# A change to a kernel

A Trainium2 kernel in raw Bass. Each change is traced through the code before it is run; then its result is given, and at the end why.

## The inputs

From the reference program:

~~~python
D_MODEL = 2048
BATCH = 1
SEQ = 256
DEPTH = 2
CHUNK = 64
N_A = DEPTH // 2
N_B = DEPTH - N_A
POOL_WINDOWS = (2, 4, 8, 16)
N_POOL_GROUPS = len(POOL_WINDOWS)
POOL_GC = D_MODEL // N_POOL_GROUPS
HEAD_DIM = 64
N_HEADS = D_MODEL // HEAD_DIM
KV_HEADS = N_HEADS // 8
GROUP = N_HEADS // KV_HEADS
WINDOW = 128
WIN_CHUNKS = WINDOW // CHUNK
ROT_DIM = HEAD_DIM // 4
ROPE_THETA = 500000.0
D_FF = ((8 * D_MODEL // 3 + 255) // 256) * 256
EPS = 1e-5
NEG = -1e30
kernel_name = "yoco_pool_swa_sink_hybrid"
_drawn_inputs = setup_inputs
def setup_inputs(seed: int = 0) -> dict:
    key = jax.random.key(seed)
    ks = jax.random.split(key, 16)
    f32 = jnp.float32
    D, F = D_MODEL, D_FF
    nrm = lambda k, shape, fan: jax.random.normal(k, shape, f32) * (fan ** -0.5)
    gain = lambda k, shape: 1.0 + 0.02 * jax.random.normal(k, shape, f32)
    return {
        "x": jax.random.normal(ks[0], (BATCH, SEQ, D), f32),
        "pool_norm": gain(ks[1], (N_A, D)),
        "pool_w": nrm(ks[2], (N_A, N_POOL_GROUPS, POOL_GC, POOL_GC), POOL_GC),
        "pool_b": 0.02 * jax.random.normal(ks[3], (N_A, N_POOL_GROUPS, POOL_GC), f32),
        "pool_scale": 0.5 + 0.1 * jax.random.normal(ks[4], (N_A, D), f32),
        "kv_norm": gain(ks[5], (D,)),
        "w_kv": nrm(ks[6], (D, 2 * KV_HEADS * HEAD_DIM), D),
        "attn_norm": gain(ks[7], (N_B, D)),
        "w_q": nrm(ks[8], (N_B, D, N_HEADS * HEAD_DIM), D),
        "sinks": jax.random.normal(ks[9], (N_B, N_HEADS), f32),
        "w_o": nrm(ks[10], (N_B, N_HEADS * HEAD_DIM, D), N_HEADS * HEAD_DIM),
        "ffn_norm": gain(ks[11], (DEPTH, D)),
        "w_gate": nrm(ks[12], (DEPTH, D, F), D),
        "w_up": nrm(ks[13], (DEPTH, D, F), D),
        "w_down": nrm(ks[14], (DEPTH, F, D), F),
        "final_norm": gain(ks[15], (D,)),
    }
def setup_inputs(seed=0):
    import zlib
    import numpy as np
    out = dict(_drawn_inputs(seed))
    spreads = {}
    factors = {'pool_norm': 5.41,
     'pool_b': 4.382,
     'kv_norm': 8.0,
     'attn_norm': 8.0,
     'sinks': 8.0,
     'ffn_norm': 2.925,
     'final_norm': 2.751}
    for name, (base, spread) in spreads.items():
        noise = np.random.default_rng([zlib.crc32(name.encode()), seed]).standard_normal(out[name].shape)
        drawn = base * np.exp(spread * noise) if base else spread * noise
        out[name] = __import__('jax').numpy.asarray(drawn.astype(out[name].dtype))
    for name, factor in factors.items():
        out[name] = (out[name] * factor).astype(out[name].dtype)
    return out
~~~

## The kernel

This version passes the check below. Parts that the changes do not touch are left out, as marked.

~~~python
from contextlib import ExitStack
from dataclasses import dataclass
import numpy as np
import concourse.bass as bass
from concourse import mybir
F32 = mybir.dt.float32
F32R = mybir.dt.float32r
ALU = mybir.AluOpType
ACT = mybir.ActivationFunctionType
AX_X = mybir.AxisListType.X
P = 128
D = 2048
S = 256
F = 5632
C = 512
T = S // P
KD = D // P
KF = F // P
NBLK = D // C
NFB = F // C
WINDOWS = (2, 4, 8, 16)
CHUNK = 64
NCH = S // CHUNK
DH = 64
GROUPS = 4
HPG = 8
PAIRS = HPG // 2
ROT = DH // 4
THETA = 500000.0
EPS = 1e-5
SCALE = DH ** -0.5
BANDW = P + max(WINDOWS)
RING = 4
LOADS_D = [(4 * i, 2, 2) for i in range(KD // 4)]
LOADS_F = [(4 * i, 2, 2) for i in range(8)] + [(32 + 3 * i, 2, 1) for i in range(4)]
def units_of(loads):
    out = []
    for k0, a, b in loads:
        out += [(k0, a, 0), (k0 + a, b, a * C)]
    return out
UNITS_D = units_of(LOADS_D)
UNITS_F = units_of(LOADS_F)
UD, UF = len(UNITS_D), len(UNITS_F)
SUM_TURNS = NFB - 2
SUM_UNITS = 19
# ... lines 46 to 52 stand in the diff
    block: int
    k0: int
    nth: int
    ready: int
    first: int
@dataclass
class Unit:
    pair: int
    form: str
    n_set: int
# ... lines 63 to 68 stand in the diff
class DownPlan:
    def __init__(self, sets, order):
        self.units, self.loads = [], []
        before = [-16 + 2 * (slot + 4) + 2 for slot in range(RING)]
        count = [0] * RING
        where = []
        for pair, text in enumerate(order):
            own = [(KF - 4 * sets[pair]) // 2] * 2
            assert text.count("s") == len(FORMS) * sets[pair] and [text.count("0"), text.count("1")] == own
            sums, k0 = 0, [4 * sets[pair]] * 2
            for mark in text:
                if mark == "s":
                    where.append((pair, FORMS[sums % len(FORMS)], sums // len(FORMS), None, None))
                    sums += 1
                else:
                    where.append((pair, "own", None, int(mark), k0[int(mark)]))
                    k0[int(mark)] += 2
        self.last_sum = [max(n for n, w in enumerate(where) if w[0] == p and w[1] != "own") for p in range(2)]
        self.end = [max(n for n, w in enumerate(where) if w[0] == p) + 1 for p in range(2)]
        needs = {}
        for n, (pair, form, n_set, m, k) in enumerate(where):
            if form == "own":
                needs.setdefault((pair, "own", m, k // 4 * 4), []).append(n)
            else:
                for slot in range(2):
                    needs.setdefault((pair, "sum", slot, 4 * n_set), []).append(n)
        tails = [[key for key in sorted(needs, key=lambda key: needs[key][0])
                  if key[0] == p and key[1] == "own" and needs[key][0] > self.last_sum[p]] for p in range(2)]
        turn = 0
        slots, loads = {}, {}
        for key in sorted(needs, key=lambda key: (needs[key][0], key[2])):
            pair, kind, m, k = key
            if kind == "sum":
                slot, block = m, 2 * pair + m
            else:
                block = 2 * pair + m
                if key in tails[pair]:
                    slot = (tails[pair].index(key) - len(tails[pair])) % RING
                else:
                    slot = 2 + turn % 2
                    turn += 1
            count[slot] += 1
            loads[key] = Load(slot, block, k, count[slot], before[slot], needs[key][0])
            self.loads.append(loads[key])
# ... lines 113 to 118 stand in the diff
        for n, (pair, form, n_set, m, k) in enumerate(where):
            if form == "own":
                dst = [(pair, m, t) for t in range(T)]
            else:
                dst = [(pair, {"B21": (0, 0), "T4": (0, 1), "B22": (1, 0)}.get(form, form))]
                dst = [(pair, *d[1]) if isinstance(d[1], tuple) else d for d in dst]
            banks.append(dst)
            for d in dst:
                opened.setdefault(d, n)
                closed[d] = n
# ... lines 129 to 139 stand in the diff
class Lap:
    n: object
    layers: int
    downs: int = 0
    def __add__(self, k):
        return Lap(self.n + k, self.layers, self.downs)
    def units(self, i=0):
        more = (SUM_UNITS - 16) * SUM_TURNS * self.layers + (len(DOWN[0].units) - 4 * UF) * self.downs
        return 8 * self.n + (more + i)
    def loads(self, slot):
        more = (-1 if slot < 2 else 1) * SUM_TURNS * self.layers + (DOWN[0].count[slot] - 4 * UF // 8) * self.downs
        return self.n + more
LAP_POOL = Lap(0, 0)
LAP_GU = [Lap(1, 0), Lap(44, 1, 1)]
LAP_GU_END = [Lap(21, 1), Lap(64, 2, 1)]
LAP_DOWN = [Lap(23, 1), Lap(66, 2, 1)]
LAP_KV = Lap(35, 1, 1)
LAP_Q = Lap(36, 1, 1)
LAP_O = Lap(40, 1, 1)
SUM_ORDER = ["B11", ("gate", 2), ("gate", 3), "B21", ("gate", 4), "T1", ("gate", 5), ("gate", 6), ("gate", 7), "T2",
             ("up", 2), "T3", "T4", ("up", 3), "B22", ("up", 4), ("up", 5), ("up", 6), ("up", 7)]
AT = {u: n for n, u in enumerate(SUM_ORDER)}
LOADED = {("gate", 2): (2, 1), ("gate", 4): (3, 1), ("gate", 6): (2, 2),
          ("up", 2): (3, 2), ("up", 4): (2, 3), ("up", 6): (3, 3)}
P1, P5, P6, P7 = 4, 5, 6, 7
JOB_GU = [4, 39]
JOB_DOWN = [26, 61]
JOB_KV = 30
JOB_Q = 31
JOB_O = 35
FILL_POOL, HI_POOL = 0, 0
FILL_DOWN, HI_DOWN = 4, 4
# ... lines 172 to 182 left out
def trunk(nc, x, pool_w, pool_rows, pool_scale, w_kv, w_q, w_o, w_gate, w_up, w_down, final_norm,
# ... lines 184 to 193 left out
    with ExitStack() as ctx:
# ... lines 195 to 273 left out
        acc = ctx.enter_context(nc.psum_tensor("acc", [P, 8, C], F32))
# ... lines 275 to 278 left out
        raw_in = [sem(f"raw_in{i}") for i in range(RING)]
        hi_ready = sem("hi_ready")
        unit_ready = sem("unit_ready")
        unit_used = sem("unit_used")
        job_out = sem("job_out")
# ... lines 284 to 298 left out
        pair_step = sem("pair_step")
# ... lines 300 to 326 left out
        band_ready = sem("band_ready")
        band0_in = sem("band0_in")
        half_in = sem("half_in")
        ident_ready = sem("ident_ready")
        consts_ready = sem("consts_ready")
        mix_full = sem("mix_full")
        mix_hi = sem("mix_hi")
        mix_free = sem("mix_free")
        ysc_done = sem("ysc_done")
        rope_step = sem("rope_step")
        kv_ready = sem("kv_ready")
        q_ready = sem("q_ready")
        s_full = sem("s_full")
        s_half = sem("s_half")
        stat = sem("stat")
        sinkd_ready = sem("sinkd_ready")
        p_exp = sem("p_exp")
        den_step = sem("den_step")
        p_norm = sem("p_norm")
        tile0_done = sem("tile0_done")
        half0_done = sem("half0_done")
        last_step = sem("last_step")
        res_ready = sem("res_ready")
        res_ready1 = sem("res_ready1")
        res_ready2 = sem("res_ready2")
        out_done = sem("out_done")
        def turn_lap(l, j):
            return LAP_GU[l] if j == 0 else LAP_GU_END[l]
        def sum_units(l, j):
            return SUM_UNITS * j + ((LAP_GU[l] + 2).units() - SUM_UNITS)
        def sum_loads(l, j, slot, n):
            each = 1 if slot < 2 else 3
            return each * j + ((LAP_GU[l] + 2).loads(slot) - each + n)
        def out_after(l, b):
            plan = DOWN[l]
            end = plan.block_end[b // 2][b % 2]
            return max(end + 4, plan.last_sum[b // 2] + 8) if b % 2 == 0 else end + 3
        SET_AT = [10 + 3 * n for n in range(4)]
        def sets_before(l, pair):
            return sum(DOWN_SETS[0]) * l + (DOWN_SETS[l][0] if pair else 0)
        def pair_bank(pair, t):
            return acc[:, bass.ds(2 * pair + t, 1), :].rearrange("p a n -> p (a n)")
        block = ctx.enter_context(nc.Block())
        @block.sync
        def _(sp):
            for t in range(T):
                for half in range(2):
                    cols = slice(half * D // 2, (half + 1) * D // 2)
                    sp.dma_start(h[:, t, cols], x_v[:, t, cols]).then_inc(x_in[2 * t + half], 16)
                if t == 0:
                    sp.dma_start(band[:, 0:1, :], bands[:, 0:1, :]).then_inc(band0_in, 16)
            sp.dma_start(gains[:, :, :], gain_cols).then_inc(gains_in, 16)
            def load(lap, i, w, k0, tiles, col):
                ready = lap.units(2 * i - 2 * RING + 2)
                if not isinstance(ready, int) or ready > 0:
                    sp.wait_ge(unit_ready, ready)
                slot = i % RING
                sp.dma_start(raw[:, slot, 0:tiles * C].rearrange("p (k n) -> p k n", k=tiles),
                             w[:, k0:k0 + tiles, bass.ds(col, C)]).then_inc(raw_in[slot], 16)
            def load_gate_up(l, j):
                for m, w in enumerate((gate_v[l], up_v[l])):
                    for i, (k0, a, b) in enumerate(LOADS_D):
                        load(turn_lap(l, j), 4 * m + i, w, k0, a + b, j * C)
            def load_sum_turn(l, j):
                before = sum_units(l, j)
                for slot, w, i, ready in ((0, gate_v[l], 0, -SUM_UNITS + AT["T4"] + 1),
                                          (1, up_v[l], 0, -SUM_UNITS + AT["B22"] + 1),
                                          (2, gate_v[l], 1, -SUM_UNITS + AT["up", 5] + 1),
                                          (3, gate_v[l], 2, 0),
                                          (2, gate_v[l], 3, AT["gate", 3] + 1),
                                          (3, up_v[l], 1, AT["gate", 5] + 1),
                                          (2, up_v[l], 2, AT["gate", 7] + 1),
                                          (3, up_v[l], 3, AT["up", 3] + 1)):
                    sp.wait_ge(unit_ready, before + ready)
                    sp.dma_start(raw[:, slot, :].rearrange("p (k n) -> p k n", k=4),
                                 w[:, 4 * i:4 * i + 4, bass.ds(j * C, C)]).then_inc(raw_in[slot], 16)
            def load_down(l):
                for one in DOWN[l].loads:
                    sp.wait_ge(unit_ready, LAP_DOWN[l].units(one.ready))
                    sp.dma_start(raw[:, one.slot, :].rearrange("p (k n) -> p k n", k=4),
                                 down_v[l][:, one.k0:one.k0 + 4, one.block * C:(one.block + 1) * C]
                                 ).then_inc(raw_in[one.slot], 16)
            sp.dma_start(raw[:, 0, 0:2 * C].rearrange("p (k n) -> p k n", k=2),
                         pool_v[0][:, 0:2, :]).then_inc(raw_in[0], 16)
# ... lines 411 to 413 left out
            for g in range(1, NBLK):
                load(LAP_POOL, g, pool_v[g], 0, 4, 0)
# ... lines 416 to 425 left out
            for i, (k0, a, c) in enumerate(LOADS_D):
                load(LAP_KV, i, kv_v, k0, a + c, 0)
            with sp.Fori(0, GROUPS) as g:
                for i, (k0, a, c) in enumerate(LOADS_D):
                    load(LAP_Q + g, i, q_v, k0, a + c, g * C)
            for n in range(0, 16, 2):
                job, i = O_FIRST[n]
                load(LAP_O, n // 2, o_v, 2 * i, 4, job * C)
            with sp.Fori(2, NBLK) as b:
                for i, (k0, a, c) in enumerate(LOADS_D):
                    load(LAP_O + b, i, o_v, k0, a + c, b * C)
# ... lines 437 to 450 left out
        def _(ac):
            def round_hi(lap, i, tiles, off, gain=None, k0=0, shift=0):
                if i % 2 == 0:
                    ac.wait_ge(raw_in[(i // 2) % RING], 16 * (lap.loads((i // 2) % RING) + i // 8 + 1))
                used = lap.units(i - RING + 1 + shift)
                if not isinstance(used, int) or used > 0:
                    ac.wait_ge(unit_used, used)
                slot = raw[:, (i // 2) % RING, off:off + tiles * C]
                if gain is None:
                    nc.scalar.activation(w_hi[:, i % RING, 0:tiles * C], slot, ACT.Copy).then_inc(hi_ready, 1)
                    return
                for kk in range(tiles):
                    last = nc.scalar.activation(w_hi[:, i % RING, kk * C:(kk + 1) * C],
                                                slot[:, kk * C:(kk + 1) * C], ACT.Copy,
# ... lines 465 to 510 left out
            def squares(job, c, blk, src=hblk):
                ac.wait_ge(job_out, job + 1)
# ... lines 513 to 524 left out
            def gate_out(l, j):
                job = JOB_GU[l] + 2 * j
                ac.wait_ge(unit_used, turn_lap(l, j).units(UD))
# ... lines 528 to 533 left out
                last.then_inc(job_out, 1)
# ... lines 535 to 560 left out
            def sum_turn(l, j):
                before = sum_units(l, j)
                for n, unit in enumerate(SUM_ORDER):
                    done = {0: -2, 1: -1, 2: 0, 3: 0}.get(n, n - RING + 1)
                    ac.wait_ge(unit_used, before + done)
                    if unit in HALF:
                        slot, off = HALF[unit]
                        if unit == "B11":
                            ac.wait_ge(raw_in[0], 16 * sum_loads(l, j, 0, 1))
                        elif unit == "B22":
                            ac.wait_ge(raw_in[1], 16 * sum_loads(l, j, 1, 1))
                        elif unit != "B21":
                            ac.wait_ge(t_sum, 4 * j + (4 * SUM_TURNS * l - 4 + int(unit[1])))
                    else:
                        first_of = (unit[0], unit[1] // 2 * 2)
                        slot, nth = LOADED[first_of]
                        off = UNITS_D[unit[1]][2]
                        if unit == first_of:
                            ac.wait_ge(raw_in[slot], 16 * sum_loads(l, j, slot, nth))
                    nc.scalar.activation(w_hi[:, n % RING, :], raw[:, slot, off:off + 2 * C],
# ... lines 581 to 586 left out
                    if n == 10:
                        ac.wait_ge(job_out, 2 * j + JOB_GU[l])
# ... lines 589 to 592 left out
                last.then_inc(job_out, 1)
            def gate_up(l, j, first):
                lap = turn_lap(l, j)
                for i in range(2 * UD):
                    k0, tiles, off = UNITS_D[i % UD]
                    round_hi(lap, i, tiles, off, shift=1 if not first and i < SUM_UNITS % RING else 0)
                    if first and l == 0:
# ... lines 600 to 606 left out
                    if first and l == 1 and i == 5:
                        turn_hi(FILL_O + 1, xT_hi, 12, G_FFN1)
                        squares(JOB_O + 3, 3, BLK_O + 3)
                    if first and i == 7:
                        root(2 + 2 * l)
                    if not first and 4 <= i < 12:
                        quad_move(l, j - 1, i - 4)
                    if not first and i == 13:
                        act_hi(l, j - 1)
                    if i == 10:
                        gate_out(l, j)
                    if first and i == 14:
                        ac.wait_ge(s_step, 5 * (l + 1))
                        nc.scalar.activation(s_hi[:, :, :, :], s_f[:, :, :, :], ACT.Copy).then_inc(s_rounded, 1)
            def down(l):
                plan, before = DOWN[l], LAP_DOWN[l].units()
                for n, unit in enumerate(plan.units):
                    ac.wait_ge(unit_used, before + n - RING + 1)
                    if n == unit.load.first or unit.form == "B22":
                        ac.wait_ge(raw_in[unit.load.slot], 16 * (LAP_DOWN[l].loads(unit.load.slot) + unit.load.nth))
                    if unit.form[0] == "T":
                        ac.wait_ge(d_sum, 4 * (sets_before(l, unit.pair) + unit.n_set) + int(unit.form[1]))
                    nc.scalar.activation(w_hi[:, n % RING, :], raw[:, unit.load.slot, unit.off:unit.off + 2 * C],
                                         ACT.Copy).then_inc(hi_ready, 1)
                    if n == 8:
                        act_hi(l, NFB - 1)
                    if n in SET_AT and SET_AT.index(n) < max(DOWN_SETS[l]):
                        m = SET_AT.index(n)
                        c = max(DOWN_SETS[0]) * l + m
                        ac.wait_ge(d_step, 5 * (c + 1))
                        nc.scalar.activation(d_hi[l][m][:, :, :, :], d_f[l][m][:, :, :, :], ACT.Copy).then_inc(d_rounded, 1)
                    for p in range(2):
                        if n == plan.last_sum[p] + 3:
                            ac.wait_ge(unit_used, before + plan.last_sum[p] + 1)
                            if p == 0:
                                ac.wait_ge(d_ready, max(DOWN_SETS[0]) * l + max(DOWN_SETS[l]))
                            elif l == 0:
                                ac.wait_ge(xt_full, 2)
                                ac.wait_ge(h_stored, BLK_DOWN[0] + 2)
                            else:
                                ac.wait_ge(pair_step, 8 * (2 * l + p))
                            nc.scalar.activation(hblk[:, 0, :], acc[:, P1, :], ACT.Copy).then_inc(d_copied, 1)
                        if l == 1 and p == 1 and n == plan.last_sum[p] + 4:
                            nc.scalar.dma_start(gfin[:, :], final_norm.partition_broadcast(P)).then_inc(gfin_in, 16)
                    for b in range(NBLK - 1):
                        if n == out_after(l, b) + 2:
                            cols = slice(b * C, (b + 1) * C)
                            squares(JOB_DOWN[l] + b, b, BLK_DOWN[l] + b, hblk if l == 0 else h[:, :, cols])
                        if l == 0 and n == out_after(l, b) + 6:
                            x_hi_part(0, b)
            gate_up(0, 0, True)
            with ac.Fori(1, NFB - 1) as j:
                sum_turn(0, j)
            gate_up(0, NFB - 1, False)
            down(0)
            def exps(item):
                g, n = item // NCH, item % NCH
                keys = CHUNK if n == 0 else 2 * CHUNK
                e = n % 2
                ac.wait_ge(sinkd_ready, item + 1)
                if item >= 2:
                    before, half = (item - 2) // NCH, ((item - 2) % NCH) // 2
                    ac.wait_ge(t_full[e], FILL_G + FILL_Q * before + 1 + half + 1)
                nc.scalar.activation(esink[:, e, :], sinkd[:, e, :], ACT.Exp)
                for j in range(PAIRS):
                    last = nc.scalar.activation(prob[:, e, j, 0:keys],
                                                acc[:, WORK + e, j * P:j * P + keys], ACT.Exp,
                                                bias=nmax[:, e, j:j + 1], scale=SCALE,
                                                accum_out=rsum[:, e, j:j + 1])
                last.then_inc(p_exp, 1)
            def q_out(job, dst):
                pair = job % 2
                for t in range(T):
                    last = nc.scalar.activation(dst[:, t, :], acc[:, 2 * pair + t, :], ACT.Copy,
                                                scale=r[:, t:t + 1])
                last.then_inc(job_out, 1)
            def kv_out(job):
                pair = job % 2
                for t in range(T):
                    k_heads = acc[:, 2 * pair + t, 0:GROUPS * DH].rearrange("p (g d) -> p g d", g=GROUPS)
                    nc.scalar.activation(k_dup[:, t, :].rearrange("p (g a d) -> p g a d", g=GROUPS, a=2),
                                         k_heads.unsqueeze(2).to_broadcast([P, GROUPS, 2, DH]), ACT.Copy,
# ... lines 689 to 691 left out
                last.then_inc(job_out, 1)
# ... lines 693 to 725 left out
            for i, (k0, tiles, off) in enumerate(UNITS_D):
                round_hi(LAP_KV, i, tiles, off, G_KV, k0)
                if i == 5:
                    turn_hi(FILL_DOWN, xT_hi, 12)
                    squares(JOB_DOWN[0] + 3, 3, BLK_DOWN[0] + 3)
                if i == 7:
                    root(3)
            for g in range(GROUPS):
                for i, (k0, tiles, off) in enumerate(UNITS_D):
                    round_hi(LAP_Q + g, i, tiles, off, G_ATTN, k0)
                    if i == 2:
                        ac.wait_ge(unit_used, (LAP_Q + g).units())
# ... lines 738 to 756 left out
            for n, (job, i) in enumerate(O_FIRST):
                k0, tiles, off = UNITS_D[i]
                round_hi(LAP_O, n, tiles, (n % 2) * 2 * C)
                if n == 2:
                    ac.wait_ge(unit_used, LAP_O.units())
# ... lines 762 to 767 left out
            for b in range(2, NBLK):
                for i, (k0, tiles, off) in enumerate(UNITS_D):
                    round_hi(LAP_O + b, i, tiles, off)
# ... lines 771 to 794 left out
        def _(ve):
            def split_lo(lap, i, tiles, off, gain=None, k0=0):
                ve.wait_ge(hi_ready, lap.units(i + 1))
                slot = raw[:, (i // 2) % RING, off:off + tiles * C]
                if gain is None:
                    nc.vector.tensor_tensor(w_lo[:, i % RING, 0:tiles * C], slot,
# ... lines 801 to 803 left out
                for kk in range(tiles):
                    last = nc.vector.scalar_tensor_tensor(
                        out=w_lo[:, i % RING, kk * C:(kk + 1) * C], in0=slot[:, kk * C:(kk + 1) * C],
# ... lines 807 to 831 left out
            def pool_out(g):
# ... lines 833 to 843 left out
                last.then_inc(job_out, 1)
# ... lines 845 to 869 left out
            def residual_out(pair, c, used, blk, fill=None, turned=0):
# ... lines 871 to 875 left out
                last.then_inc(job_out, 1)
# ... lines 877 to 882 left out
            def up_out(l, j):
                job = JOB_GU[l] + 2 * j + 1
                pair = (JOB_GU[l] + 1) % 2
                ve.wait_ge(unit_used, turn_lap(l, j).units(2 * UD))
                ve.wait_ge(job_out, job)
# ... lines 888 to 891 left out
                last.then_inc(job_out, 1)
# ... lines 893 to 928 left out
            def act_turn(l, j, pb):
                ve.wait_ge(job_out, JOB_GU[l] + 2 * j + 2)
# ... lines 931 to 936 left out
            def quad_turn(l, j, t):
                ve.wait_ge(job_out, JOB_GU[l] + 2 * j + 2)
# ... lines 939 to 961 left out
            def sum_turn(l, j):
# ... lines 963 to 965 left out
                halves = {name: raw[:, slot, off:off + 2 * C] for name, (slot, off) in HALF.items()}
                for n, unit in enumerate(SUM_ORDER):
# ... lines 968 to 970 left out
                    else:
                        off = UNITS_D[unit[1]][2]
                        src = raw[:, LOADED[unit[0], unit[1] // 2 * 2][0], off:off + 2 * C]
                    nc.vector.tensor_tensor(w_lo[:, n % RING, :], src, w_hi[:, n % RING, :].bitcast(F32),
                                            ALU.subtract).then_inc(unit_ready, 1)
                    if n == 0:
                        ve.wait_ge(raw_in[1], 16 * sum_loads(l, j, 1, 1))
# ... lines 978 to 1030 left out
            def common_out(l, j):
                ve.wait_ge(common_step, 4 * (SUM_TURNS * l + j))
                ve.wait_ge(job_out, JOB_GU[l] + 2 * j + 1)
# ... lines 1034 to 1037 left out
                last.then_inc(job_out, 1)
            def gate_up(l, j, first):
                lap = turn_lap(l, j)
                for i in range(2 * UD):
                    k0, tiles, off = UNITS_D[i % UD]
                    split_lo(lap, i, tiles, off)
                    if first and l == 1 and i == 0:
                        turn_lo(HI_O, xT_lo, xT_hi, 8, G_FFN1)
                    if first and l == 0:
# ... lines 1047 to 1052 left out
                    if first and l == 1:
                        if i == 2:
                            residual_out((JOB_O + 3) % 2, 3, LAP_GU[1].units(), BLK_O + 3, FILL_O)
                        if i == 5:
                            turn_lo(HI_O + 1, xT_lo, xT_hi, 12, G_FFN1)
                    if first and i == 6:
                        sum_up(3 if l == 0 else BLK_O + 3)
                    if first and i == 8:
                        invert(2 + 2 * l)
                        ve.wait_ge(r_ready, 3 + 2 * l)
                    if first and i == 12:
                        act_sums(l)
                    if first and i == 15:
                        act_sums_lo(l)
                    if not first and i == 2:
                        common_up(l, j - 1)
                        common_out(l, j - 1)
                    if not first and i in (3, 4):
                        quad_turn(l, j - 1, i - 3)
                    if not first and i == 14:
                        act_lo(l, j - 1)
            def down_sums(l, m):
                c = max(DOWN_SETS[0]) * l + m
                xa = dsum.rearrange("p (h k) (t s) -> p h k t s", h=2, t=T)
                a11, a12, a21, a22 = (xa[:, h, :, t, :] for t in range(T) for h in range(2))
                f = d_f[l][m]
                if m == 0:
                    ve.wait_ge(at_full, NFB * (l + 1))
                    ve.wait_ge(unit_used, LAP_DOWN[l].units())
                else:
                    ve.wait_ge(d_step, 5 * c)
                nc.vector.tensor_tensor(dsum[:, :, :], hT_hi[:, 4 * m:4 * m + 4, :].bitcast(F32),
                                        hT_lo[:, 4 * m:4 * m + 4, :].bitcast(F32), ALU.add).then_inc(d_step, 1)
                ve.wait_ge(d_step, 5 * c + 1)
                nc.vector.tensor_tensor(f[:, 0, :, :], a21, a22, ALU.add).then_inc(d_step, 1)
                nc.vector.tensor_tensor(f[:, 2, :, :], a11, a21, ALU.subtract).then_inc(d_step, 1)
                ve.wait_ge(d_step, 5 * c + 2)
                nc.vector.tensor_tensor(f[:, 1, :, :], f[:, 0, :, :], a11, ALU.subtract).then_inc(d_step, 1)
                ve.wait_ge(d_step, 5 * c + 4)
                nc.vector.tensor_tensor(f[:, 3, :, :], a12, f[:, 1, :, :], ALU.subtract).then_inc(d_step, 1)
            def down_sums_lo(l, m):
                ve.wait_ge(d_rounded, max(DOWN_SETS[0]) * l + m + 1)
                nc.vector.tensor_tensor(d_lo[l][m][:, :, :, :], d_f[l][m][:, :, :, :], d_hi[l][m][:, :, :, :].bitcast(F32),
                                        ALU.subtract).then_inc(d_ready, 1)
            def pair_common(l, p, step):
                first = slice(2 * p * C, (2 * p + 1) * C)
                second = slice((2 * p + 1) * C, (2 * p + 2) * C)
                c = 8 * (2 * l + p)
                if step == 0:
                    ve.wait_ge(unit_used, LAP_DOWN[l].units(DOWN[l].last_sum[p] + 1))
                    nc.vector.tensor_tensor(h[:, 0, first], acc[:, P1, :], h[:, 0, first], ALU.add).then_inc(pair_step, 1)
                    ve.wait_ge(d_copied, 2 * l + p + 1)
                    nc.vector.tensor_tensor(hblk[:, 0, :], acc[:, P6, :], hblk[:, 0, :], ALU.add).then_inc(pair_step, 1)
                if step == 1:
                    ve.wait_ge(pair_step, c + 2)
                    nc.vector.tensor_tensor(hblk[:, 1, :], acc[:, P7, :], hblk[:, 0, :], ALU.add).then_inc(pair_step, 1)
                    ve.wait_ge(pair_step, c + 3)
                    nc.vector.tensor_tensor(h[:, 1, first], hblk[:, 1, :], h[:, 1, first], ALU.add).then_inc(pair_step, 1)
                if step == 2:
                    ve.wait_ge(pair_step, c + 4)
                    nc.vector.tensor_tensor(hblk[:, :, :], acc[:, P5:P5 + 1, :].to_broadcast([P, T, C]), hblk[:, :, :],
                                            ALU.add).then_inc(banks_free, 1)
                if step == 3:
                    ve.wait_ge(banks_free, 2 * l + p + 1)
                    nc.vector.tensor_tensor(h[:, :, second], hblk[:, :, :], h[:, :, second],
                                            ALU.add).then_inc(pair_step, 4)
            def down_out(l, b):
                used = LAP_DOWN[l].units(DOWN[l].block_end[b // 2][b % 2] + 1)
                pair = (JOB_DOWN[l] + b) % 2
                ve.wait_ge(pair_step, 8 * (2 * l + b // 2 + 1))
                if l == 0:
                    residual_out(pair, b, used, BLK_DOWN[0] + b, None, b)
                    ve.wait_ge(job_out, JOB_DOWN[0] + b + 1)
                    return
                ve.wait_ge(unit_used, used)
                cols = slice(b * C, (b + 1) * C)
                for t in range(T):
                    last = nc.vector.tensor_tensor(h[:, t, cols], pair_bank(pair, t), h[:, t, cols], ALU.add)
                last.then_inc(job_out, 1)
            def down(l):
                plan, before = DOWN[l], LAP_DOWN[l].units()
                due = {}
                for n, unit in enumerate(plan.units):
                    ve.wait_ge(hi_ready, before + n + 1)
                    src = raw[:, unit.load.slot, unit.off:unit.off + 2 * C]
                    nc.vector.tensor_tensor(w_lo[:, n % RING, :], src, w_hi[:, n % RING, :].bitcast(F32),
                                            ALU.subtract).then_inc(unit_ready, 1)
                    halves = {name: raw[:, slot, off:off + 2 * C] for name, (slot, off) in HALF.items()}
# ... lines 1141 to 1148 stand in the diff
                        ve.wait_ge(d_sum, c + 1)
                        nc.vector.tensor_tensor(halves["T2"], halves["B22"], halves["T1"],
                                                ALU.subtract).then_inc(d_sum, 1)
                        due[n + 1], due[n + 2] = ("T3", c), ("T4", c)
                    if n in due:
                        form, c = due[n]
                        ve.wait_ge(d_sum, c + 2)
                        if form == "T3":
                            nc.vector.tensor_tensor(halves["T3"], halves["T2"], halves["B11"],
                                                    ALU.subtract).then_inc(d_sum, 1)
                        else:
                            nc.vector.tensor_tensor(halves["T4"], halves["B21"], halves["T2"],
                                                    ALU.subtract).then_inc(d_sum, 1)
                    if n == 2:
                        up_out(l, NFB - 1)
                    if 3 <= n < 7:
                        act_turn(l, NFB - 1, n - 3)
                    if n == 9:
                        act_lo(l, NFB - 1)
                    if n + 1 in SET_AT and SET_AT.index(n + 1) < max(DOWN_SETS[l]):
                        down_sums(l, SET_AT.index(n + 1))
                    if n - 1 in SET_AT and SET_AT.index(n - 1) < max(DOWN_SETS[l]):
                        down_sums_lo(l, SET_AT.index(n - 1))
                    for p in range(2):
                        if 0 <= n - plan.last_sum[p] - 4 < 4:
                            pair_common(l, p, n - plan.last_sum[p] - 4)
                    for b in range(NBLK - 1):
                        if n == out_after(l, b):
                            down_out(l, b)
                        if l == 0 and 1 <= n - out_after(l, b) < 5:
                            h_turn(0, b, [n - out_after(l, b) - 1])
                        if l == 0 and n == out_after(l, b) + 7:
# ... lines 1181 to 1251 left out
            for i, (k0, tiles, off) in enumerate(UNITS_D):
                split_lo(LAP_KV, i, tiles, off, G_KV, k0)
                if i == 2:
                    residual_out((JOB_DOWN[0] + 3) % 2, 3, LAP_KV.units(), BLK_DOWN[0] + 3, None, TURNED)
# ... lines 1256 to 1259 left out
            for g in range(GROUPS):
                for i, (k0, tiles, off) in enumerate(UNITS_D):
                    if g >= 2 and i == 2:
                        attention_step(g - 2, 7)
                    split_lo(LAP_Q + g, i, tiles, off, G_ATTN, k0)
# ... lines 1265 to 1279 left out
            for n, (job, i) in enumerate(O_FIRST):
                k0, tiles, off = UNITS_D[i]
# ... lines 1282 to 1290 left out
            for b in range(2, NBLK):
                for i, (k0, tiles, off) in enumerate(UNITS_D):
                    split_lo(LAP_O + b, i, tiles, off)
                    if b == 3 and i in (4, 7):
                        x_lo_part(1, i // 6, G_FFN1)
                    if b == 2 and i == 0:
                        residual_out(JOB_O % 2, 0, LAP_O.units(14), BLK_O, FILL_DOWN)
                        ve.wait_ge(job_out, JOB_O + 1)
                    if b == 2 and i == 4:
                        residual_out((JOB_O + 1) % 2, 1, LAP_O.units(16), BLK_O + 1, None, TURNED + 1)
                        ve.wait_ge(job_out, JOB_O + 2)
                    if i < 4:
                        h_turn(1, b - 2, [i])
                    if b == 3 and i == 5:
                        residual_out((JOB_O + 2) % 2, 2, (LAP_O + 3).units(), BLK_O + 2, None, TURNED + TURNED_O)
# ... lines 1306 to 1338 left out
            last_pair = (JOB_DOWN[1] + 3) % 2
            first_cols, second_cols = slice(0, C // 2), slice(C // 2, C)
            done = finish(0, [(slice(0, C), pair_bank(last_pair, 0), (tile0_done, 1))], 0)
            finish(1, [(first_cols, pair_bank(last_pair, 1), (half0_done, 1)),
                       (second_cols, acc[:, TURN, 0:C // 2], (unit_used, LAP_DOWN[1].units(len(DOWN[1].units))))], done)
        @block.tensor
        def _(te):
            def product(lap, i, at_hi, at_lo, k0, tiles, pair, first, last_unit, tokens=range(T), item=None):
                te.wait_ge(unit_ready, lap.units(i + 1))
                w = i % RING
                for kk in range(tiles):
                    k = k0 + kk
                    cols = slice(kk * C, (kk + 1) * C)
                    for t in tokens:
                        tok = slice(t * P, (t + 1) * P)
                        dst = pair_bank(pair, t)
                        end = last_unit and kk == tiles - 1
                        nc.tensor.matmul(dst, at_hi[:, k, tok], w_hi[:, w, cols], start=first and kk == 0, stop=False)
                        nc.tensor.matmul(dst, at_hi[:, k, tok], w_lo[:, w, cols], start=False, stop=False)
                        last = nc.tensor.matmul(dst, at_lo[:, k, tok], w_hi[:, w, cols], start=False, stop=end)
# ... lines 1359 to 1363 left out
            def pair_free(job):
                if not isinstance(job, int) or job >= 2:
                    te.wait_ge(job_out, job - 1)
# ... lines 1367 to 1375 left out
            def mix(g, tokens=range(T)):
                for t in tokens:
                    te.wait_ge(band_ready, t + 1 if g == 0 else t + 3)
                for b in range(2):
                    if MIX[g] == WORK and g > 0:
                        te.wait_ge(mix_free, 2 * MIX.index(WORK, 0 if g == 2 else 2) + b + 1)
# ... lines 1382 to 1417 left out
            te.wait_ge(job_out, 1)
# ... lines 1419 to 1421 left out
            te.wait_ge(job_out, 2)
# ... lines 1423 to 1425 left out
            te.wait_ge(job_out, 3)
            turn(hblk, FILL_POOL + 2)
            def sum_turn(l, j):
# ... lines 1429 to 1442 left out
                def of_sum(form):
                    return (lambda kk: s_hi[:, form, kk, :]), (lambda kk: s_lo[:, form, kk, :])
                for n, unit in enumerate(SUM_ORDER):
# ... lines 1446 to 1460 left out
                    else:
                        m, u = unit
                        if u == 2:
                            te.wait_ge(job_out, 2 * j + (JOB_GU[l] + (0 if m == "up" else -1)))
# ... lines 1465 to 1478 left out
            def gate_up(l, j, first):
                lap = turn_lap(l, j)
                for m in range(2):
                    job = JOB_GU[l] + 2 * j + m
                    pair_free(job)
                    for u, (k0, tiles, _) in enumerate(UNITS_D):
                        if first and m == 0 and u % 2 == 0:
# ... lines 1486 to 1492 left out
                        if first and m == 0 and u == 2:
                            te.wait_ge(job_out, JOB_GU[l])
                            turn(hblk, [FILL_POOL + 3, FILL_O + 1][l])
            def down(l):
                plan, before = DOWN[l], LAP_DOWN[l].units()
                te.wait_ge(at_lo, NFB * l + NFB - 1)
                asked = set()
                for n, unit in enumerate(plan.units):
                    if l == 1 and n >= len(plan.units) - RING:
                        break
                    p = unit.pair
                    if unit.form == "own":
                        touched = [2 * p + unit.block]
                    else:
                        touched = {"B21": [2 * p], "T4": [2 * p], "B22": [2 * p + 1]}.get(unit.form, [])
                    for b in touched:
                        if b not in asked:
                            pair_free(JOB_DOWN[l] + b)
                            asked.add(b)
                    if unit.form == "own":
# ... lines 1513 to 1517 left out
                    k1, k2 = 4 * unit.n_set, 4 * unit.n_set + 2
                    banks = {"B11": acc[:, P1, :], "B21": pair_bank((JOB_DOWN[l] + 2 * p) % 2, 0),
                             "T1": acc[:, P5, :], "T2": acc[:, P6, :], "T3": acc[:, P7, :],
                             "T4": pair_bank((JOB_DOWN[l] + 2 * p) % 2, 1),
                             "B22": pair_bank((JOB_DOWN[l] + 2 * p + 1) % 2, 0)}
                    if unit.form == "B11" and unit.n_set == 0:
# ... lines 1524 to 1527 left out
                    if p == 0 and unit.form == "T1" or unit.n_set >= DOWN_SETS[l][0]:
                        te.wait_ge(d_ready, max(DOWN_SETS[0]) * l + unit.n_set + 1)
                    te.wait_ge(unit_ready, before + n + 1)
                    for kk in range(2):
                        cols = slice(kk * C, (kk + 1) * C)
                        start, stop = unit.opens[0] and kk == 0, unit.closes[0] and kk == 1
                        if unit.form in ("B11", "B21", "T4"):
                            k = (k1 if unit.form == "B11" else k2) + kk
                            tok = second_tok if unit.form == "T4" else first_tok
                            x_hi, x_lo = hT_hi[:, k, tok], hT_lo[:, k, tok]
                        else:
                            form = {"T1": 0, "T2": 1, "T3": 2, "B22": 3}[unit.form]
                            x_hi, x_lo = d_hi[l][unit.n_set][:, form, kk, :], d_lo[l][unit.n_set][:, form, kk, :]
                        dst = banks[unit.form]
# ... lines 1542 to 1545 left out
            def down_product(l, n, unit, tokens):
                te.wait_ge(unit_ready, LAP_DOWN[l].units(n + 1))
                for kk in range(2):
                    k = unit.k0 + kk
                    cols = slice(kk * C, (kk + 1) * C)
                    for t in tokens:
                        tok = slice(t * P, (t + 1) * P)
                        dst = pair_bank((JOB_DOWN[l] + 2 * unit.pair + unit.block) % 2, t)
# ... lines 1554 to 1566 left out
            for u, (k0, tiles, _) in enumerate(UNITS_D):
# ... lines 1568 to 1572 left out
                if u == 2:
                    te.wait_ge(job_out, JOB_KV)
# ... lines 1575 to 1674 left out
            for b in range(2, NBLK):
                pair_free(JOB_O + b)
                for u, (k0, tiles, _) in enumerate(UNITS_D):
                    product(LAP_O + b, u, oT_hi, oT_lo, k0, tiles, (JOB_O + b) % 2, u == 0, u == UD - 1)
                    if b == 3 and u == 5:
                        te.wait_ge(job_out, JOB_O + 3)
# ... lines 1681 to 1686 left out
            units = DOWN[1].units
            ends = range(len(units) - RING, len(units))
            for n in ends:
                last = down_product(1, n, units[n], [0])
            last.then_inc(tile0_done, 1)
            tok = slice((T - 1) * P, T * P)
            for part in range(2):
                dst = (pair_bank((JOB_DOWN[1] + NBLK - 1) % 2, T - 1)[:, 0:C // 2], acc[:, TURN, 0:C // 2])[part]
                for n in ends:
                    for kk in range(2):
                        k = units[n].k0 + kk
                        cols = slice(kk * C + part * C // 2, kk * C + (part + 1) * C // 2)
                        begin = part == 1 and n == ends[0] and kk == 0
                        end = n == ends[-1] and kk == 1
                        nc.tensor.matmul(dst, hT_hi[:, k, tok], w_hi[:, n % RING, cols], start=begin, stop=False)
                        nc.tensor.matmul(dst, hT_hi[:, k, tok], w_lo[:, n % RING, cols], start=False, stop=False)
                        last = nc.tensor.matmul(dst, hT_lo[:, k, tok], w_hi[:, n % RING, cols], start=False, stop=end)
# ... lines 1704 to 1708 left out
        def _(gp):
# ... lines 1710 to 1723 left out
            def store(job, c):
                gp.wait_ge(job_out, job + 1)
# ... lines 1726 to 1729 left out
            with gp.Fori(0, NBLK) as b:
                store(JOB_DOWN[0] + b, b)
# ... lines 1732 to 1748 left out
            gp.wait_ge(job_out, JOB_KV + 1)
            rotate(k_dup, HPG, 0).then_inc(kv_ready, 1)
            for g in range(GROUPS):
                gp.wait_ge(job_out, JOB_Q + g + 1)
# ... lines 1753 to 1756 left out
            with gp.Fori(0, NBLK - 1) as b:
                gp.wait_ge(job_out, JOB_DOWN[1] + b + 1)
# ... lines 1759 to 1778 left out
    both = np.stack([np.concatenate([cos, cos], 1), np.concatenate([-sin, sin], 1)]).astype(np.float32)
# ... lines 1780 to 1805 left out
~~~

## The check

Each version is built for the chip and then run in the instruction-level simulator with its race detector on. The run must end, and the outputs must be finite and agree with the reference within bounds. A version can fail by a data race, a semaphore race, a deadlock, NaN or inf, wrong values, a read of memory that it has not written, or a refusal by the build. The simulator fills memory that was never written with NaN and refuses most reads of bytes that still belong to an earlier tile.

## Change 1, to the kernel above

~~~diff
--- before.py
+++ after.py
@@ -46,7 +46,7 @@
 FORMS = ("B11", "B21", "T1", "T2", "T3", "T4", "B22")
 HALF = {"B11": (0, 0), "B21": (0, 2 * C), "T1": (1, 0), "T2": (1, 0), "T3": (0, 0), "T4": (0, 2 * C), "B22": (1, 2 * C)}
 DOWN_SETS = [(2, 2), (3, 4)]
-DOWN_ORDER = [('00000000s0ss0s0ss0s000s0ss0s1ss1s01111111111111111', '00s0ss0s0ss0s000s0ss0s0ss0s00000111111111111111111'), ('00000000s0ss0s0ss0s00s1ss1s1ss1s1s1ss1s1ss1s001111111', '0s0ss0s0ssss0ss0s0ssss0ss0s0ssss0ss0s0sss011111111111111')]
+DOWN_ORDER = [('000000000000s0ss0s0ss0s001s1ss1s1ss1s1111111111111', '00s0ss0s0ss0s000s0ss0s0ss0s00000111111111111111111'), ('000000000000s0ss0s0ss0s11s1ss1s1ss1s11s1ss1s1ss1s1111', '00sss0ss0ss00sss0ss0ss00sss0ss0ss00sss1ss1ss111111111111')]
 @dataclass
 class Load:
     slot: int
@@ -63,6 +63,7 @@
     block: int
     k0: int
     load: Load
+    second: object
     off: int
     opens: tuple
     closes: tuple
@@ -113,6 +114,7 @@
             before[slot] = 1 + max(n for n in needs[key]
                                    if kind == "own" or m == 0 and where[n][1] in ("B11", "B21", "T3", "T4")
                                    or m == 1 and where[n][1] not in ("B11", "B21"))
+        self.loads.sort(key=lambda one: (one.ready, one.first, one.slot))
         self.count = count
         opened, closed = {}, {}
         banks = []
@@ -129,11 +131,11 @@
         self.block_end = [[max(closed[p, m, t] for t in range(T)) for m in range(2)] for p in range(2)]
         for n, (pair, form, n_set, m, k) in enumerate(where):
             if form == "own":
-                load, off = loads[pair, "own", m, k // 4 * 4], k % 4 * C
+                load, second, off = loads[pair, "own", m, k // 4 * 4], None, k % 4 * C
             else:
                 slot, off = HALF[form]
-                load = loads[pair, "sum", slot, 4 * n_set]
-            self.units.append(Unit(pair, form, n_set, m, k, load, off,
+                load, second = loads[pair, "sum", slot, 4 * n_set], loads[pair, "sum", 1, 4 * n_set]
+            self.units.append(Unit(pair, form, n_set, m, k, load, second, off,
                                    tuple(opened[d] == n for d in banks[n]), tuple(closed[d] == n for d in banks[n])))
 DOWN = [DownPlan(DOWN_SETS[l], DOWN_ORDER[l]) for l in range(2)]
 @dataclass
@@ -1141,8 +1143,7 @@
                     if unit.form != "own":
                         c = 4 * (sets_before(l, unit.pair) + unit.n_set)
                     if unit.form == "B11":
-                        two = plan.loads[plan.loads.index(unit.load) + 1]
-                        ve.wait_ge(raw_in[1], 16 * (LAP_DOWN[l].loads(1) + two.nth))
+                        ve.wait_ge(raw_in[1], 16 * (LAP_DOWN[l].loads(1) + unit.second.nth))
                         nc.vector.tensor_tensor(halves["T1"], halves["T1"], halves["B11"],
                                                 ALU.subtract).then_inc(d_sum, 1)
                     if unit.form == "T1":
~~~

### Trace

1. The hunks, in order.
 - `DOWN_ORDER`: three of four strings change (layer 0 pair 0, layer 1 pairs 0 and 1). This moves units, raw slots, `last_sum`, `block_end`, and triggers derived from them.
 - `Unit.second`: a new field between `load` and `off`.
 - `self.loads.sort(...)`: alters the sync queue's order of down loads into `raw` slots 0 to 3.
 - Unit construction: `second` is the slot 1 load of the same set, or None.
 - Vector `down`: the B11 wait on `raw_in[1]` uses `unit.second.nth`.

2. Do the strings meet the assert? With KF = 44, 2 sets need 14 s and 18 of each digit, 3 sets need 21 and 16, 4 sets need 28 and 14.
 - Layer 0 pair 0: 12 zeros, `s0ss0s0ss0s` at 12-22, `001` at 23-25, `s1ss1s1ss1s` at 26-36, ones at 37-49. That gives 18, 18 and 14.
 - Layer 1 pair 0: 12 zeros, sums at 12-22, `11` at 23-24, sums at 25-35, `11` at 36-37, sums at 38-48, `1111` at 49-52. That gives 16, 16, 21 and length 53.
 - Layer 1 pair 1: 2+9+2+9+2+9+2+9+12 = 56, with 14, 14 and 28.
 The totals stay 100 and 109 units, so the ring phase of later laps holds.

3. Does the dataclass order fit? `Unit(pair, form, n_set, m, k, load, second, off, ...)` matches the fields pair, form, n_set, block, k0, load, second, off. For B11, `second` is `loads[pair, "sum", 1, 4*n_set]`, the load the old index+1 found. Sorting separates the two loads, so the new field is needed, and it is right.

4. Can the sorted load queue deadlock or overwrite a live slot? Within one slot `ready` rises, so `nth` order survives. A load at the head waits for a `ready` no larger than those behind it, so progress needs `ready <= first` for each load.
 - Layer 0 start: slot 0 ready -6, slot 1 -4, slot 2 -2, slot 3 0. These match the last gate/up loads, whose units 8-9, 10-11, 12-13, 14-15 release them.
 - Layer 1 middle: (44,47) is slot 3, (49,50) slot 2 ready 43, (51,52) slot 3 ready 48, (53,54) slot 2 ready 51. The set at 55 has slot 0 ready 47 and slot 1 ready 49.
 - Layer 1 end: units 97 to 108 are six tail loads in slots 2,3,0,1,2,3. The slot 3 load for 99 is ready at 95.
 Each is at most its first need. `unit_ready` follows the Vector split, which waited for the Scalar read through `hi_ready`. This place holds.

5. Are T2, T3 and T4 formed before their units? With T1 at n, T2 is formed at n, T3 at n+1, T4 at n+2. In `sss0ss0ss`, T1 is at offset 2, T2 at 4, T3 at 5 and T4 at 7, so each comes later than its forming step. The slot 1 release counts B22, the last user of the set. This closes. `d_ready` reaches 1 at Vector unit 11, before the first T1 at 15.

6. Layer 0 outputs: `last_sum[0]` = 36. Block 0 closes at T4, unit 34, so `out_after(0,0)` = max(38, 44) = 44. Block 1 closes at 49, so `out_after(0,1)` = 52. `pair_common` runs at 40-43. Block 0 goes out before block 1, as `job_out` counting needs.

7. Layer 1 pair 0: `last_sum[0]` = 48 (B22 of set 2). Set 2 has B11 38, B21 40, T1 41, T2 43, T3 45, T4 46, B22 48. Block 0's last writer is T4 at 46. Block 1's last writer is the own unit at 52.
 - `return max(end + 4, plan.last_sum[b // 2] + 8) if b % 2 == 0 else end + 3`
 - Block 0: max(50, 56) = 56.
 - Block 1: 52 + 3 = 55.
 The old string had `last_sum` 43, giving 51 and 55. The order of the two outputs is now reversed. Does anything hold block 1's output back until block 0's is done?

8. Vector at n = 55: the `pair_common` loop comes first, with 55 - 48 - 4 = 3, so step 3 runs and raises `pair_step` by 4 to 24. The loop over b then matches `n == out_after(1, 1)`. `down_out(1, 1)` waits `pair_step` >= 8*(2+0+1) = 24 and `unit_used` for units 0 to 52. Neither depends on block 0's output. It adds pair `(61+1)%2` = 0, banks 0 and 1, into `h`, and raises `job_out` from 61 to 62. `down_out(1, 0)` comes only at n = 56.

9. Who takes `job_out` = 62 to mean block 0 is out? Unit 53 is the first own unit of pair 1, so `touched` is [2] and `pair_free(63)` gives `te.wait_ge(job_out, 62)`. That passes after block 1's output. Block 2's pair is (61+2)%2 = 1, banks 2 and 3, the same as block 0's pair (61+0)%2 = 1. The PE may therefore write banks 2 and 3 from unit 53 on, with `start` at its first matmul, while block 0's finished sums are still unread.

10. Does another wait order Vector's read at 56 against it? `down_out(1, 0)` waits `unit_used` >= units(47), long met, and the same `pair_step` 24. Reaching n = 56 needs `hi_ready` for unit 56. Scalar's wait there is `before + 56 - 4 + 1` = 53 used units, 0 to 52, which excludes unit 53. On the PE side unit 53 waits only `unit_ready` for its own split and `job_out` 62. The only B11 wait that could matter sits at unit 55. So nothing orders the matmuls of unit 53 or 54 with the Vector read of banks 2 and 3. The Trainium skill's PSUM page says two engines on one bank and quadrant at once is a collision and that the hardware does not arbitrate.

11. Other users of the count: Scalar's `squares(JOB_DOWN[1] + 0, ...)` at n = 58 waits `job_out` >= 62 and is passed `h` columns 0 to 511. That count no longer proves Vector's update at 56 finished. The gpsimd loop at the tail waits `JOB_DOWN[1] + b + 1` with the same mistaken meaning; its body is left out.

12. Is a deadlock met earlier? Vector at 55 waits for slot 1's load (ready 49), `banks_free` 3 from step 2 at 54, and PE units up to 52. Those PE units need nothing later from Vector. Scalar at 55 needs 52 used units. Progress reaches the racing pair.

13. Weighing: the load sort, the `second` field and the new strings' slot use hold. The fault is the exchange at 55 and 56, where `job_out` 62 is raised by the wrong block. The missing order between the PE writes of unit 53 and Vector's read of banks 2 and 3 exists on every schedule. The race detector should meet the unordered access first. The forecast is a data race in the second layer's down projection.

Verdict before the run: it fails with a data race (chance of passing: 4 in 100).

### Result

The version failed with a data race.

~~~text
PsumBankConflict: PSUM bank conflict (core 0): PE WRITE(acc) and the earlier DVE READ(acc) both use PSUM bank 2, partitions 0-31, and nothing orders them: the earlier instruction is DVE instruction #1423 and engine PE is only synchronized with DVE instructions through #1421.
Prior Instruction I-5335 : DVE TensorTensor wait:S[unit_used]>=633 out=[dt.float32@h_49_set:[[4096, 128], [1, 512]]] in=[dt.float32@acc_set+1024:[[4096, 128], [1, 512]], dt.float32@h_49_set:[[4096, 128], [1, 512]]] op=AluOpType.add 
Current Instruction I-10152 :  PE Matmult wait:S[unit_ready]>=640 out=[dt.float32@acc_set+1024:[[4096, 128], [1, 512]]] in=[dt.float32r@w_hi_63_set+1024:[[4096, 128], [1, 512]], dt.float32r@hT_hi_50_set+4096:[[11264, 128], [1, 128]]] start_tensor_calc=True stop_tensor_calc=False tile_size=(128, 128) tile_position=(0, 0) 
~~~

## Trying a fix

Steps 8 to 10 found it. The base is 586: the prior instruction's `unit_used` 633 is base + 47 (block 0 closed at 46), and the current one's `unit_ready` 640 is base + 54 (unit 53). `out_after` must keep block 1's output behind block 0's.

~~~diff
--- before.py
+++ after.py
@@ -363,5 +363,7 @@
             plan = DOWN[l]
             end = plan.block_end[b // 2][b % 2]
-            return max(end + 4, plan.last_sum[b // 2] + 8) if b % 2 == 0 else end + 3
+            if b % 2 == 0:
+                return max(end + 4, plan.last_sum[b // 2] + 8)
+            return max(end + 3, out_after(l, b - 1) + 4)
         SET_AT = [10 + 3 * n for n in range(4)]
         def sets_before(l, pair):
~~~

In layer 1, block 0 now goes out at 56 and block 1 at 60, so `job_out` 62 means block 0. Vector at 56 needs PE units through 52, at 60 through 56; block 3 is first touched by B22 at 63, so no printed wait closes a cycle. Layer 0 keeps 44 and 52. The gap of 4 is that of the old 51 and 55, and it keeps the two `squares` calls apart. Left-out waits before B11 at 55, or a hidden later fault, remain the risk. Chance of passing: 85 in 100.

The patched version passed the check.

The run confirms that firing block 1's output at 60, behind block 0's at 56, cures the fault and uncovers no later one; the patched version was not run on a chip. A gap of 1 would already restore the count's order, so the 4 holds banks 0 and 1 longer than that needs; no smaller gap was run. The printed triggers show no other place to mend: block 2 goes out at 104.

## Why change 1 failed

The deciding rule is in the code: a bare count names a block only if blocks finish in that order. Before the change the outputs fell at 51 and 55, which kept it so. By the Trainium skill's PSUM page, a TensorE write overlapping a VectorE read of one bank and quadrant is an unarbitrated collision. A chip is exposed to harm; that overlap was not run.

The trace in hindsight. The forecast before the first run was right. Steps 7 to 10 decided it, and the message bears out step 10's finding that no other wait orders the pair. Step 11's second use of the count, `squares` at 58 trusting `job_out` 62, is sound in the patched version, because block 0 raises 62 itself at 56. Step 11's remark on the gpsimd loop rested on a left-out body, as it said.

To carry over. When a schedule string or trigger formula changes and several outputs share one counting semaphore, compute every output's trigger and check that they still fire in the order the count assumes.
